# A change to a kernel

A Trainium2 kernel in raw Bass. Each change is traced through the code before it is run; then its result is given, and at the end why.

## The inputs

From the reference program:

~~~python
D_MODEL = 1024
BATCH = 1
SEQ = 256
DEPTH = 1
HEAD_DIM = 64
ROT_DIM = HEAD_DIM // 4
ROPE_THETA = 500000.0
N_HEADS_A = 8
MOBA_BLOCK = 256
MOBA_TOPK = 3
MOBA_CHUNK = 64
DIL_PAIRS = ((128, 1), (512, 4), (2048, 16))
HEADS_PER_GROUP_B = 4
N_HEADS_B = HEADS_PER_GROUP_B * len(DIL_PAIRS)
WIDTH_A = N_HEADS_A * HEAD_DIM
WIDTH_B = N_HEADS_B * HEAD_DIM
WIDTH_B_OUT = HEADS_PER_GROUP_B * HEAD_DIM
IN_COLS = 3 * WIDTH_A + 3 * WIDTH_B + 2 * D_MODEL
N_EXPERTS = 32
TOP_K = 4
D_FF = D_MODEL
SWIGLU_LIMIT = 7.0
SWIGLU_ALPHA = 1.702
EXPERT_BLOCK = 128
NORM_EPS = 1e-5
kernel_name = "moba_dilated_gated_moe_hybrid"
_drawn_inputs = setup_inputs
def setup_inputs(seed: int = 0) -> dict:
    key = jax.random.key(seed)
    ks = jax.random.split(key, 20)
    f32 = jnp.float32
    nrm = lambda k, shape, s: jax.random.normal(k, shape, f32) * s
    L, D, E, F = DEPTH, D_MODEL, N_EXPERTS, D_FF
    return {
        "x": nrm(ks[0], (BATCH, SEQ, D), 1.0),
        "ln_mix_g": 1.0 + nrm(ks[1], (L, D), 0.02),
        "w_in": nrm(ks[2], (L, D, IN_COLS), D ** -0.5),
        "b_gate_a": nrm(ks[3], (L, D), 0.02),
        "b_gate_b": nrm(ks[4], (L, D), 0.02),
        "w_o_a": nrm(ks[5], (L, WIDTH_A, D), WIDTH_A ** -0.5),
        "w_o_b": nrm(ks[6], (L, WIDTH_B_OUT, D), WIDTH_B_OUT ** -0.5),
        "w_out": nrm(ks[7], (L, D, D), D ** -0.5),
        "ln_ffn_g": 1.0 + nrm(ks[8], (L, D), 0.02),
        "w_router": nrm(ks[9], (L, D, E), D ** -0.5),
        "b_router": nrm(ks[10], (L, E), 0.01),
        "w_gate": nrm(ks[11], (L, E, D, F), D ** -0.5),
        "b_gate": nrm(ks[12], (L, E, F), 0.01),
        "w_up": nrm(ks[13], (L, E, D, F), D ** -0.5),
        "b_up": nrm(ks[14], (L, E, F), 0.01),
        "w_down": nrm(ks[15], (L, E, F, D), F ** -0.5),
        "b_down": nrm(ks[16], (L, E, D), 0.01),
        "ln_final_g": 1.0 + nrm(ks[17], (D,), 0.02),
    }
def setup_inputs(seed=0):
    import zlib
    import numpy as np
    out = dict(_drawn_inputs(seed))
    spreads = {}
    factors = {'b_gate_a': 8.0,
     'b_gate_b': 21.472,
     'b_gate': 23.994,
     'b_up': 34.946,
     'b_down': 22.798,
     'ln_final_g': 23.799,
     'ln_mix_g': 2.675,
     'b_router': 3.093}
    for name, (base, spread) in spreads.items():
        noise = np.random.default_rng([zlib.crc32(name.encode()), seed]).standard_normal(out[name].shape)
        drawn = base * np.exp(spread * noise) if base else spread * noise
        out[name] = __import__('jax').numpy.asarray(drawn.astype(out[name].dtype))
    for name, factor in factors.items():
        out[name] = (out[name] * factor).astype(out[name].dtype)
    return out
~~~

## The kernel

This version passes the check below. Parts that the changes do not touch are left out, as marked.

~~~python
from contextlib import ExitStack
import concourse.bass as bass
from concourse import mybir
P = 128
D = 1024
KT = D // P
SEQ = 256
NB = SEQ // P
HD = 64
HEADS_A = 8
HEADS_G = 4
DILATIONS = (1, 4, 16)
BAND = 128
NG = len(DILATIONS)
WIDTH_A = HEADS_A * HD
WIDTH_B = NG * HEADS_G * HD
QKV = 3 * WIDTH_A + 3 * WIDTH_B
ROT = 16
SCALE = HD ** -0.5
EPS = 1e-5
E = 32
TOP_K = 4
SLOTS = 64
MAX_OVER = SEQ * TOP_K // (SLOTS + 1)
PIECES = 6
RING = 10
RUN = 4
PARTS = 4
LIMIT = 7.0
ALPHA = 1.702
FAR = 4096.0
HIDE = -1.0e30
# ... lines 33 to 36 left out
ALU = mybir.AluOpType
ACT = mybir.ActivationFunctionType
AX = mybir.AxisListType
CHUNK = 512
QK_CHUNKS = {0: 0, 1: 4, 3: 8, 4: 12, 5: 16}
V_CHUNKS = {2: (0, 512), 6: (512, 512), 7: (1024, 256)}
GATE_CHUNK0 = 8
N_CHUNKS = 12
CHUNK_COL = [0, 512, 1024, 1536, 2048, 2560, 3072, 3584, 3840, 4352, 4864, 5376]
QA, KA, QB, KB = 0, 4, 8, 14
C_ID, C_TRI, C_ONE, C_IOTA, C_EID, C_COS, C_SIN, C_PAIR = 0, 128, 256, 384, 448, 449, 481, 513
N_CONST = 577
MASK_A = [(0, 128), (128, 256)]
MASK_B = [(384, 384), (768, 768)]
N_MASK = 1536
# ... lines 52 to 75 left out
            at = MASK_B[b][0] + g * keys
            m[:, at:at + keys][(back >= 0) & (back % dil == 0) & (back <= dil * BAND)] = 0.0
    return c, m
def layer(nc, x, ln_mix_g, w_in, b_gate_a, b_gate_b, w_o_a, w_o_b, w_out, ln_ffn_g, w_router, b_router,
          w_gate, b_gate, w_up, b_up, w_down, b_down, ln_final_g, consts, masks, out):
    ctx = ExitStack()
    def sb(name, shape, dt=F32):
        return ctx.enter_context(nc.sbuf_tensor(name, shape, dt))
    def sem(name):
        return ctx.enter_context(nc.semaphore(name))
    with ctx:
        wg_at = nc.sbuf_base + (-nc.sbuf_base) % 32
        wg = sb("wg", [P, KT, D])
        wu = sb("wu", [P, KT, D])
        wd = sb("wd", [P, KT, D])
        slots = [wu[:, 0:4, :], wu[:, 4:8, :], wd[:, 0:4, :], wd[:, 4:8, :]]
        slots = [s.rearrange("p a f -> p (a f)").rearrange("p (k c) -> p k c", c=CHUNK) for s in slots]
        w_hi = nc.alloc_sbuf_tensor_at("w_hi", [P, 2, KT, CHUNK], F32R, offset=wg_at)
        w_lo = nc.alloc_sbuf_tensor_at("w_lo", [P, 4, KT, CHUNK], F32R, offset=wg_at + KT * D * 4)
        woa = wu[:, 0:4, :]
        wob = wu[:, 4:6, :]
        wo_hi, wo_lo = [t[:, 0:2].rearrange("p s k c -> p (s k c)").rearrange("p (k n) -> p k n", n=D) for t in (w_hi, w_lo)]
        wo = wd
        xs = sb("xs", [P, NB, D])
        xn_at = nc.sbuf_base + (-nc.sbuf_base) % 32
        xn = sb("xn", [P, NB, D])
        h_t = sb("h_t", [P, KT, SEQ])
        h_lo = nc.alloc_sbuf_tensor_at("h_lo", [P, NB, KT, P], F32R, offset=xn_at)
        h_hi = nc.alloc_sbuf_tensor_at("h_hi", [P, NB, KT, P], F32R, offset=xn_at + NB * D * 4)
        o_hi, o_lo = [t[:].rearrange("p b k t -> p (b k t)").rearrange("p (k t) -> p k t", t=SEQ) for t in (h_hi, h_lo)]
        attn = sb("attn", [P, 20 * SEQ + N_MASK])
        qk_t = attn[:, 0:20 * SEQ].rearrange("p (k t) -> p k t", t=SEQ)
        msk = attn[:, 20 * SEQ:20 * SEQ + N_MASK]
        mix_t = qk_t[:, 0:8, :]
        gates_at = nc.sbuf_base + (-nc.sbuf_base) % 32
        gates = sb("gates", [P, 2, KT, SEQ])
        o_t = sb("o_t", [P, 6, SEQ])
        work_at = nc.sbuf_base + (-nc.sbuf_base) % 32
        work = sb("work", [P, 4608])
        v_tok = sb("v_tok", [P, NB, 1280])
        slot_wv = nc.alloc_sbuf_tensor_at("slot_wv", [P, RUN, D], F32, offset=work_at + 2560 * 4)
        slot_xh = nc.alloc_sbuf_tensor_at("slot_xh", [P, RUN, D], F32, offset=xn_at)
        slot_gt = nc.alloc_sbuf_tensor_at("slot_gt", [P, RUN, D], F32, offset=gates_at)
        stage = [work[:, 0:512], work[:, 512:1024]]
        rot_a = work[:, 1024:1152]
        rot_b = work[:, 1152:1280]
        probs = [work[:, 0:768], work[:, 768:1536]]
        masked = [work[:, 1536:2304], work[:, 2304:3072]]
        p_t = [work[:, 3072:3840], work[:, 3840:4608]]
        cst = sb("cst", [P, N_CONST])
        rows = sb("rows", [24, P])
        rows_at = nc.sbuf_base + (-nc.sbuf_base) % 32
        rows_f = sb("rows_f", [2, RUN * P])
        cols = sb("cols", [P, 32])
        bias_at = nc.sbuf_base + (-nc.sbuf_base) % 32
        bias_raw = sb("bias_raw", [P, 2, 512])
        bias_tab = nc.alloc_sbuf_tensor_at("bias_tab", [P, 2, 512], F32R, offset=bias_at)
        w_rt = sb("w_rt", [P, KT, E])
        b_rt = sb("b_rt", [P, E])
        stat = sb("stat", [P, 64])
        ring = [attn[:, 8 * SEQ:24 * SEQ].rearrange("p (k c) -> p k c", c=D), slot_wv]
        ring += [t[:, 4 * j:4 * j + 4, :] for t in (wg, wu) for j in range(2)]
        ring += [slot_gt, wd[:, 0:4, :], wd[:, 4:8, :], slot_xh]
        y_out, g_fin = ring[0][:, 0:NB, :], ring[8][:, 0, :]
        def every_fourth(ap, r):
            return ap[:, :].rearrange("p (c r) -> p r c", r=RUN)[:, r, :]
        x_rows, g_act, sig = work[:, 1792:2304], v_tok[:, 1, 768:1280], attn[:, 24 * SEQ:26 * SEQ]
        a_rows = nc.alloc_sbuf_tensor_at("a_rows", [P, 512], F32, offset=rows_at)[:]
        u_act = a_rows
        y_bufs = [attn[:, 0:D], attn[:, D:2 * D]]
# ... lines 146 to 149 left out
        sel = work[:, 0:128].rearrange("p (b c) -> p b c", c=SLOTS)
        pick_bias = nc.alloc_sbuf_tensor_at("pick_bias", [P, 2 * SLOTS], F32R, offset=work_at + 128 * 4)
        bias_hi = nc.alloc_sbuf_tensor_at("bias_hi", [P, 2, 512], F32R, offset=gates_at)
        sel_p = work[:, 1536:1792].rearrange("p (b c) -> p b c", c=2 * SLOTS)
        iota_o = work[:, 256:320]
# ... lines 155 to 168 left out
        ps = ctx.enter_context(nc.psum_tensor("ps", [P, 8, 512], F32))
        G, U, X, DN, Y = 0, 1, 2, 3, 4
        PROJ = ((0, 1), (4, 5))
        MIX = (0, 1, 6, 7)
        PV = 7
        SCORES = ((3, 2), (5, 4), (3, 2), (5, 4), (3, 2), (3, 5), (3, 2), (3, 5))
        LATE = (5, 6, 7)
        COPIED_BEFORE = (0, 0, 2, 4, 6, 9, 11, 13)
        ident = cst[:, C_ID:C_ID + P]
        tri = cst[:, C_TRI:C_TRI + P]
        ones = cst[:, C_ONE:C_ONE + P]
        iota = cst[:, C_IOTA:C_IOTA + 64]
        pairs_id = cst[:, C_PAIR:C_PAIR + 64].rearrange("p (h e) -> p h e", e=E)
        ld_x = [sem(f"ld_x{b}") for b in range(NB)]
        ld_mix, ld_cst, ld_msk, ld_rows, ld_small = sem("ld_mix"), sem("ld_cst"), sem("ld_msk"), sem("ld_rows"), sem("ld_small")
        ld_first = [sem(f"ld_first{q}") for q in range(PARTS)]
        ld_chunk = [sem(f"ld_chunk{s}") for s in range(4)]
        ld_wo, ld_wout, ld_gfin, ld_bdn = sem("ld_wo"), sem("ld_wout"), sem("ld_gfin"), sem("ld_bdn")
        ld_ring = [sem(f"ld_ring{s}") for s in range(RING)]
        wo_used = sem("wo_used")
        o_hi_ready, o_lo_ready = sem("o_hi_ready"), sem("o_lo_ready")
        oproj_done, wout_done = sem("oproj_done"), sem("wout_done")
        sq_act = sem("sq_act")
        sq_done, var_ready, rstd_ready, xn_ready = sem("sq_done"), sem("var_ready"), sem("rstd_ready"), sem("xn_ready")
        neg_half = sem("neg_half")
        rows_turned, cols_ready = sem("rows_turned"), sem("cols_ready")
        x_turned, h_ready, h_lo_ready = sem("x_turned"), sem("h_ready"), sem("h_lo_ready")
        hi_ready, lo_ready = sem("hi_ready"), sem("lo_ready")
        proj_done, proj_read = sem("proj_done"), sem("proj_read")
        rot_step, rotated = sem("rot_step"), sem("rotated")
        qk_turned, qk_ready = sem("qk_turned"), sem("qk_ready")
        scored, soft_step, row_max, exp_done, probs_ready = sem("scored"), sem("soft_step"), sem("row_max"), sem("exp_done"), sem("probs_ready")
        p_turned, p_ready = sem("p_turned"), sem("p_ready")
        pv_done, o_ready = sem("pv_done"), sem("o_ready")
        gate_done, gate_read = sem("gate_done"), sem("gate_read")
        gates_ready = sem("gates_ready")
        mix_step, mix_ready = sem("mix_step"), sem("mix_ready")
        res_ready = sem("res_ready")
        ld_bias, bias_hi_ready, bias_lo_ready = sem("ld_bias"), sem("bias_hi_ready"), sem("bias_lo_ready")
        logit_done, rt_step = sem("logit_done"), sem("rt_step")
        rt_exp_in, rt_exp = sem("rt_exp_in"), sem("rt_exp")
        chosen_ready, prob_ready = sem("chosen_ready"), sem("prob_ready")
        pos_done, prob_turned, prob_t_ready = sem("pos_done"), sem("prob_turned"), sem("prob_t_ready")
        count_done, nov_ready, ostart_done, tab_ready, tab_done, over_ready = (
            sem("count_done"), sem("nov_ready"), sem("ostart_done"), sem("tab_ready"), sem("tab_done"), sem("over_ready"))
        pieces_used = sem("pieces_used")
        pick_ready = sem("pick_ready")
        sel_ready, gathered, x_rows_ready = sem("sel_ready"), sem("gathered"), sem("x_rows_ready")
        xg_turned, xg_ready = sem("xg_turned"), sem("xg_ready")
        g_ready, sig_done, act_ready = sem("g_ready"), sem("sig_done"), sem("act_ready")
        sel_step, g_step, u_step, selp_step = sem("sel_step"), sem("g_step"), sem("u_step"), sem("selp_step")
        a_turned, a_t_ready, y_ready = sem("a_turned"), sem("a_t_ready"), sem("y_ready")
        selp_ready, sel_turned, sel_t_ready = sem("selp_ready"), sem("sel_turned"), sem("sel_t_ready")
        combined = sem("combined")
        fin_sum = sem("fin_sum")
        fin_step, fin_ready, stored = sem("fin_step"), sem("fin_ready"), sem("stored")
        x_v = x[0].rearrange("(b p) d -> b p d", p=P)
        out_v = out[0].rearrange("(b p) d -> b p d", p=P)
        win_v = w_in[0].rearrange("(k p) n -> p k n", p=P)
        row_v = [t[0].rearrange("(k p) -> k p", p=P) for t in (ln_mix_g, b_gate_a, b_gate_b)]
        expert_v = [t[0].rearrange("e (j p r) f -> e j p r f", p=P, r=RUN) for t in (w_gate, w_up, w_down)]
        units = [("a", h, None) for h in range(HEADS_A)]
        units += [("b", 2 * q + j, b) for q in range(HEADS_G // 2) for b in range(NB) for j in range(2)]
        N_UNITS = len(units)
        def unit_rows(u):
            kind, h, b = units[u]
            if kind == "a":
                return [(0, 0, 128, MASK_A[0][0]), (1, 128, 256, MASK_A[1][0])]
            return [(b, 0, MASK_B[b][1], MASK_B[b][0])]
        def unit_blocks(u):
            kind, h, b = units[u]
            if kind == "a":
                return [(0, 0, 0, HD * h, True, True), (1, 128, 0, HD * h, True, False),
                        (1, 256, 1, HD * h, False, True)]
            last = NG * (b + 1) - 1
            return [(b, P * (g * (b + 1) + kb), kb, WIDTH_A + HD * (HEADS_G * g + h),
                     g == 0 and kb == 0, g * (b + 1) + kb == last) for g in range(NG) for kb in range(b + 1)]
        def unit_out(u):
            kind, h, b = units[u]
            return (h // 2 if kind == "a" else 4 + h // 2), h % 2
        def width(u):
            return len(unit_blocks(u)) * P
        def parts_after(u):
            return [(GATE_CHUNK0 + 1 + u // 4, q) for q in ((0,), (1,), (2, 3), ())[u % 4]]
# ... lines 253 to 258 left out
            def chunk(c):
                if c >= 4:
                    sp.wait_ge(proj_done, NB * (c - 3))
                n = V_CHUNKS[c][1] if c in V_CHUNKS else CHUNK
                sp.dma_start(slots[c % 4][:, :, 0:n], win_v[:, :, CHUNK_COL[c]:CHUNK_COL[c] + n])\
                  .then_inc(ld_chunk[c % 4], 16)
            def piece(n, e):
                m, j = n % PIECES // 2, n % 2
                sp.dma_start(ring[n % RING][:], expert_v[m][e, j]).then_inc(ld_ring[n % RING], 16)
# ... lines 268 to 331 left out
        def _(pool):
            pool.memset(stat[:, 60:62], -0.5).then_inc(neg_half, 1)
            pool.wait_ge(neg_half, 1)
            for n in range(3 * NB):
                pool.wait_ge(var_ready, n + 1)
                pool.tensor_tensor(stat[:, 12 + n:13 + n], stat[:, 6 + n:7 + n], stat[:, 60:61], ALU.pow)\
                    .then_inc(rstd_ready, 1)
        @block.scalar
        def _(act):
            act.dma_start(rows[0:8, :], row_v[0]).then_inc(ld_mix, 16)
            def split_hi(c, q):
                n = V_CHUNKS[c][1] if c in V_CHUNKS else CHUNK
                act.activation(w_hi[:, c % 2, 2 * q:2 * q + 2, 0:n], slots[c % 4][:, 2 * q:2 * q + 2, 0:n], ACT.Copy)\
                   .then_inc(hi_ready, 1)
            def chunk_loaded(c):
                if c == N_CHUNKS:
                    act.wait_ge(ld_wo, 32)
                else:
                    act.wait_ge(ld_chunk[c % 4], 16 * (c // 4 + (c % 4 > 0)))
            def split_hi_chunk(c):
                chunk_loaded(c)
                for q in range(PARTS):
                    split_hi(c, q)
            for q in range(PARTS):
                act.wait_ge(ld_first[q], 16)
                split_hi(0, q)
            act.wait_ge(ld_x[1], 16)
            act.activation(work[:, 1024:2048], xs[:, 1, :], ACT.Square, accum_out=stat[:, 1:2]).then_inc(sq_act, 1)
            split_hi_chunk(1)
            qk_seen = 0
            for c in range(8):
                for b in range(NB):
                    act.wait_ge(proj_done, NB * c + b + 1)
                    if c in QK_CHUNKS:
                        if qk_seen >= 2:
                            act.wait_ge(qk_turned, qk_seen - 1)
                        act.activation(stage[b], ps[:, PROJ[c % 2][b], :], ACT.Copy).then_inc(proj_read, 1)
                        qk_seen += 1
                    else:
                        at, n = V_CHUNKS[c]
                        act.activation(v_tok[:, b, at:at + n], ps[:, PROJ[c % 2][b], 0:n], ACT.Copy).then_inc(proj_read, 1)
                if c + 2 <= GATE_CHUNK0:
                    split_hi_chunk(c + 2)
            def evac_gate(t):
                act.wait_ge(gate_done, t + 1)
                act.activation(gates[:, t // 8, t % 8, :], ps[:, t % 2, 0:SEQ], ACT.Identity,
                               bias=cols[:, 8 + t:9 + t]).then_inc(gate_read, 1)
            def exps(u):
                for n, (b, at, w, _m) in enumerate(unit_rows(u)):
                    s = n_soft[u] + n
                    act.wait_ge(row_max, s + 1)
                    act.activation(probs[u % 2][:, at:at + w], masked[u % 2][:, at:at + w], ACT.Exp,
                                   bias=stat[:, 20 + (s % 4):21 + (s % 4)], scale=SCALE,
                                   accum_out=stat[:, 24 + (s % 4):25 + (s % 4)]).then_inc(exp_done, 1)
            def evac_o(t):
                act.wait_ge(pv_done, tile_end[t] + 1)
                act.activation(o_t[:, t, :], ps[:, PV, SEQ * (t % 2):SEQ * (t % 2) + SEQ], ACT.Copy).then_inc(o_ready, 1)
            act.wait_ge(ld_bias, 16 * 8)
            act.activation(bias_hi[2 * E:P], bias_raw[2 * E:P], ACT.Copy).then_inc(bias_hi_ready, 1)
            act.activation(bias_tab[0:2 * E], bias_raw[0:2 * E], ACT.Copy).then_inc(bias_hi_ready, 1)
            act.wait_ge(cols_ready, 2)
            act.wait_ge(bias_lo_ready, 1)
            tiles_out = 0
            for u in range(N_UNITS):
                if u >= 2:
                    act.wait_ge(p_turned, u - 1)
                exps(u)
                evac_gate(u)
                for c, q in parts_after(u):
                    if q == 0:
                        chunk_loaded(c)
                        act.wait_ge(gate_done, 4 * (c - GATE_CHUNK0 - 1))
                    split_hi(c, q)
                while tiles_out < len(tile_end) and 2 * tile_end[tiles_out] + 2 <= u - 1:
                    evac_o(tiles_out)
                    tiles_out += 1
            def split_o(t0, t1):
                act.wait_ge(o_ready, t1)
                act.activation(o_hi[:, t0:t1, :], o_t[:, t0:t1, :], ACT.Copy).then_inc(o_hi_ready, 1)
            act.wait_ge(gate_done, 16)
            split_o(0, 5)
# ... lines 413 to 415 left out
            split_o(5, 6)
            act.wait_ge(gate_read, 16)
            for v in (gates[:, :, 0:2, :], gates[:, :, 2:KT, :]):
                act.activation(v, v, ACT.Sigmoid).then_inc(gates_ready, 1)
            for b in range(NB):
                act.wait_ge(rt_exp_in, b + 1)
                act.activation(top_e[:, 4 * b:4 * b + 4], top_v[:, 8 * b:8 * b + 4], ACT.Exp,
                               bias=stat[:, 30 + b:31 + b], accum_out=stat[:, 32 + b:33 + b]).then_inc(rt_exp, 1)
            def item_sigmoid(n):
                act.wait_ge(g_ready, n + 1)
                act.activation(sig, g_act, ACT.Sigmoid, scale=ALPHA).then_inc(sig_done, 1)
            def turned_selection(pairs, bank=DN):
                act.wait_ge(sel_turned, pairs)
                act.activation(sel_t, ps[:, bank, 0:SEQ], ACT.Copy).then_inc(sel_t_ready, 1)
            def gathered_out(n):
                act.wait_ge(gathered, n + 1)
                act.activation(x_rows, ps[:, X, :], ACT.Copy).then_inc(x_rows_ready, 1)
            def turned_activation(n):
                act.wait_ge(a_turned, n + 1)
                act.activation(a_t.rearrange("p (h j) c -> p j h c", h=2),
                               ps[:, G, :].rearrange("p (j h c) -> p j h c", h=2, c=SLOTS), ACT.Copy)\
                   .then_inc(a_t_ready, 1)
            def item_out(n, side, y_pair):
                act.wait_ge(pieces_used, n * PIECES + 6)
                for h in range(2):
                    act.activation(y_pair[SLOTS * side:SLOTS * side + SLOTS, 512 * h:512 * h + 512],
                                   ps[SLOTS * h:SLOTS * h + SLOTS, DN, :], ACT.Copy).then_inc(y_ready, 1)
            def pair(i, first=False, last=False):
                for side in range(2):
                    n = i * 2 + side
                    item_sigmoid(n)
                    if not (last and side):
                        gathered_out(n + 1)
                    if side == 0 and not first:
                        turned_selection(i)
                    if last and side:
                        turned_selection(E // 2, bank=X)
                    turned_activation(n)
                    item_out(n, side, y_bufs[i % 2])
            gathered_out(0)
            act.wait_ge(prob_turned, 1)
            act.activation(prob_t, ps[0:E, DN, 0:SEQ], ACT.Copy).then_inc(prob_t_ready, 1)
            pair(0, first=True)
            for i in range(1, E // 2 - 1):
                pair(i)
            pair(E // 2 - 1, last=True)
            act.wait_ge(over_ready, 1)
            count = act.value_load(over_i[0:1, 16:17], min_val=0, max_val=MAX_OVER)
# ... lines 464 to 478 left out
        def _(pe):
            def turn(out_ap, in_ap):
                n = in_ap.shape[0]
                return pe.transpose(out_ap, in_ap, ident[0:n, 0:n])
# ... lines 483 to 485 left out
            def turn_input(b):
                pe.wait_ge(xn_ready, b + 1)
                for h in range(2):
                    for k in range(4):
                        mm = turn(ps[:, 2 + 2 * b + h, P * k:P * k + P], xn[:, b, P * (4 * h + k):P * (4 * h + k) + P])
                    mm.then_inc(x_turned, 1)
            qk_turns = 0
            def turn_qk(c):
                nonlocal qk_turns
                for b in range(NB):
                    pe.wait_ge(rotated, qk_turns + 1)
                    if qk_turns >= 2:
                        pe.wait_ge(qk_ready, qk_turns - 1)
                    for k in range(4):
                        mm = turn(ps[:, 2 + b, P * k:P * k + P], stage[b][:, P * k:P * k + P])
                    mm.then_inc(qk_turned, 1)
                    qk_turns += 1
            def lo_by_hi(c, b, bank, n, last=False):
                pe.wait_ge(h_lo_ready, 2 * (b + 1))
                for k in range(KT):
                    mm = pe.matmul(ps[:, bank, 0:n], h_lo[:, b, k, :], w_hi[:, c % 2, k, 0:n],
                                   start=False, stop=(last and k == KT - 1))
                return mm
            def hi_by_lo(c, b, bank, n, last=False):
                for k in range(KT):
                    if k % 2 == 0:
                        pe.wait_ge(lo_ready, PARTS * c + k // 2 + 1)
                    mm = pe.matmul(ps[:, bank, 0:n], h_hi[:, b, k, :], w_lo[:, c % 4, k, 0:n],
                                   start=False, stop=(last and k == KT - 1))
                return mm
            for c in range(8):
# ... lines 517 to 524 left out
                for b in range(NB):
# ... lines 526 to 530 left out
                    for k in range(KT):
                        if k % 4 == 0:
                            pe.wait_ge(h_ready, 2 * b + k // 4 + 1)
                        if k % 2 == 0:
                            pe.wait_ge(hi_ready, PARTS * c + k // 2 + 1)
                        pe.matmul(ps[:, bank, 0:n], h_hi[:, b, k, :], w_hi[:, c % 2, k, 0:n], start=(k == 0), stop=False)
                    if b == 0:
                        lo_by_hi(c, b, bank, n)
                        if c == 0:
                            turn_input(1)
                        mm = hi_by_lo(c, b, bank, n, last=True)
                    else:
                        hi_by_lo(c, b, bank, n)
                        mm = lo_by_hi(c, b, bank, n, last=True)
                    mm.then_inc(proj_done, 1)
                if c >= 1 and (c - 1) in QK_CHUNKS:
# ... lines 547 to 557 left out
                for g in range(NG):
                    hh = HEADS_G * g + h
                    r = HD * (hh % 2)
                    q, k = qk_t[r:r + HD, QB + hh // 2, :], qk_t[r:r + HD, KB + hh // 2, :]
                    at = g * keys
                    parts.append((ps[:, base + at // 512, at % 512:at % 512 + keys], q[:, P * b:P * b + P], k[:, 0:keys]))
                return parts
            def scores(q):
                if COPIED_BEFORE[q]:
                    pe.wait_ge(p_ready, COPIED_BEFORE[q])
                elif q == 1:
                    pe.wait_ge(proj_read, NB * 8)
                for even, odd in zip(score_parts(2 * q), score_parts(2 * q + 1)):
                    for out_ap, lhs, rhs in (even, odd):
                        mm = pe.matmul(out_ap, lhs, rhs, start=True, stop=True)
                mm.then_inc(scored, 1)
            def gate_tile(t):
                c = GATE_CHUNK0 + t // 4
                if t % 4 == 0:
                    pe.wait_ge(hi_ready, PARTS * (c + 1))
                    pe.wait_ge(lo_ready, PARTS * (c + 1))
                if t >= 2:
                    pe.wait_ge(gate_read, t - 1)
                elif t == 0:
                    pe.wait_ge(proj_read, NB * 7)
                cut = slice(P * (t % 4), P * (t % 4) + P)
                for k in range(KT):
                    pe.matmul(ps[:, t % 2, 0:SEQ], w_hi[:, c % 2, k, cut], h_hi[:, :, k, :], start=(k == 0), stop=False)
                    pe.matmul(ps[:, t % 2, 0:SEQ], w_hi[:, c % 2, k, cut], h_lo[:, :, k, :], start=False, stop=False)
                    mm = pe.matmul(ps[:, t % 2, 0:SEQ], w_lo[:, c % 4, k, cut], h_hi[:, :, k, :],
                                   start=False, stop=(k == KT - 1))
                mm.then_inc(gate_done, 1)
            def turn_probs(u):
                base = SCORES[u // 2][u % 2]
                pe.wait_ge(probs_ready, n_soft[u + 1])
                for (_b, at, _k, _v, _f, _l) in unit_blocks(u):
                    mm = turn(ps[:, base + at // 512, at % 512:at % 512 + P], probs[u % 2][:, at:at + P])
                mm.then_inc(p_turned, 1)
            def weigh_values(q):
                t = unit_out(2 * q)[0]
                pe.wait_ge(p_ready, 2 * q + 2)
                if t >= 1:
                    pe.wait_ge(o_ready, t)
                for n in range(len(unit_blocks(2 * q))):
                    for u in (2 * q, 2 * q + 1):
                        (b, at, kb, v, first, last) = unit_blocks(u)[n]
                        half = unit_out(u)[1]
                        at_t = SEQ * (t % 2) + P * b
                        mm = pe.matmul(ps[HD * half:HD * half + HD, PV, at_t:at_t + P],
                                       v_tok[:, kb, v:v + HD], p_t[u % 2][:, at:at + P], start=first, stop=last,
                                       skip_group_check=True)
                mm.then_inc(pv_done, 1)
            pe.wait_ge(qk_ready, 10)
            pe.wait_ge(cols_ready, 2)
            scores(0)
            for q in range(N_UNITS // 2):
                gate_tile(2 * q)
                if q + 1 < N_UNITS // 2 and q + 1 not in LATE:
# ... lines 616 to 624 left out
            def mixer_product(m, tiles, columns):
                for k in tiles:
                    pe.matmul(ps[:, MIX[m % 4], columns], wo_hi[:, k, P * m:P * m + P], o_hi[:, k, :],
                              start=(k == tiles[0]), stop=False)
                    pe.matmul(ps[:, MIX[m % 4], columns], wo_hi[:, k, P * m:P * m + P], o_lo[:, k, :], start=False, stop=False)
                    mm = pe.matmul(ps[:, MIX[m % 4], columns], wo_lo[:, k, P * m:P * m + P], o_hi[:, k, :],
                                   start=False, stop=(k == tiles[-1]))
                return mm
            def mixer_a(m):
                if m < 2:
                    pe.wait_ge(gate_read, 15 + m)
                elif m >= 4:
                    pe.wait_ge(mix_ready, m - 3)
                mixer_product(m, range(0, 4), slice(0, SEQ))
            pe.wait_ge(lo_ready, PARTS * (N_CHUNKS + 1))
            pe.wait_ge(o_lo_ready, 1)
            mixer_a(0)
            for m in range(KT):
# ... lines 643 to 646 left out
                if m == 0:
                    pe.wait_ge(lo_ready, PARTS * (N_CHUNKS + 1) + 2)
                    pe.wait_ge(o_lo_ready, 2)
                mixer_product(m, range(4, 6), slice(SEQ, 2 * SEQ)).then_inc(oproj_done, 1)
            pe.wait_ge(ld_wout, 32)
            def out_product(b, h, ks=range(KT)):
                for k in ks:
                    if b == 0 and h == 0:
                        pe.wait_ge(mix_ready, k + 1)
                    mm = pe.matmul(ps[:, 2 + 2 * b + h, :], mix_t[:, k, P * b:P * b + P],
                                   wo[:, k, 512 * h:512 * h + 512], start=(k == 0), stop=(k == KT - 1))
                    if (b, h) == (1, 1) and k % 4 == 3:
                        mm.then_inc(wo_used, 1)
                if k == KT - 1 and (b, h) != (1, 1):
                    mm.then_inc(wout_done, 1)
            def turn_residual(b, h):
                pe.wait_ge(res_ready, 2 * b + h + 1)
                if b == 1:
                    pe.wait_ge(h_ready, 4 + h + 1)
                for k in range(4):
                    mm = turn(ps[:, 6 + h, P * k:P * k + P], every_fourth(xs[:, b, 512 * h:512 * h + 512], k))
                mm.then_inc(x_turned, 1)
            def logits_of(b, ks=range(KT)):
                for k in ks:
                    if k % 4 == 0:
                        pe.wait_ge(h_ready, 4 + 2 * b + k // 4 + 1)
                    mm = pe.matmul(ps[:, b, 0:E], h_t[:, k, P * b:P * b + P], w_rt[:, k, :],
                                   start=(k == 0), stop=(k == KT - 1))
                if k == KT - 1:
                    mm.then_inc(logit_done, 1)
# ... lines 677 to 695 left out
            pe.wait_ge(chosen_ready, 1)
            pe.matmul(ps[:, X, 0:E], tri, chosen[:, 0, :], start=True, stop=True)
            pe.matmul(ps[:, X, E:2 * E], ones, chosen[:, 0, :], start=True, stop=False)
            pe.wait_ge(chosen_ready, 2)
            pe.matmul(ps[:, X, E:2 * E], tri, chosen[:, 1, :], start=False, stop=True).then_inc(pos_done, 1)
            for b in range(NB):
                mm = pe.matmul(ps[0:E, G, 0:1], chosen[:, b, :], ones[:, 0:1], start=(b == 0), stop=(b == NB - 1))
            mm.then_inc(count_done, 1)
            def gather(n):
                pe.wait_ge(sel_ready, n + 1)
                for b in range(NB):
                    for h in range(2):
                        mm = pe.matmul(ps[SLOTS * h:SLOTS * h + SLOTS, X, :], sel[:, b, :],
                                       xs[:, b, 512 * h:512 * h + 512], start=(b == 0), stop=(b == NB - 1),
                                       skip_group_check=True)
                mm.then_inc(gathered, 1)
            def turn_rows(bank, rows_ap):
                for j in range(4):
                    mm = turn(ps[:, bank, P * j:P * j + P], every_fourth(rows_ap, j))
                return mm
            def turn_gathered(n):
                pe.wait_ge(x_rows_ready, n + 1)
                turn_rows(X, x_rows).then_inc(xg_turned, 1)
            def turn_activation(n):
                pe.wait_ge(act_ready, n + 1)
                turn_rows(G, a_rows).then_inc(a_turned, 1)
            def product(m, e, bank, lhs, bias=True, again=None):
                if bias:
                    if m == 0:
# ... lines 725 to 738 left out
            def down(n, again=None):
                product(2, n, DN, a_t, bias=False, again=again)
            def turn_selection(pairs, outputs, bank=DN):
                if bank == DN:
                    pe.wait_ge(y_ready, outputs)
                pe.wait_ge(selp_ready, pairs)
                for b in range(NB):
                    mm = turn(ps[:, bank, P * b:P * b + P], sel_p[:, b, :])
                mm.then_inc(sel_turned, 1)
            def combine(pairs, slots, y_pair, bs=range(NB)):
                pe.wait_ge(sel_t_ready, pairs)
                for b in bs:
                    for h in range(2):
                        mm = pe.matmul(ps[:, Y + 2 * b + h, :], sel_t[0:slots, P * b:P * b + P],
                                       y_pair[0:slots, 512 * h:512 * h + 512], start=False, stop=False,
                                       skip_group_check=True)
                        mm.then_inc(combined, 1)
# ... lines 756 to 762 left out
            pe.wait_ge(prob_t_ready, 1)
            pe.matmul(ps[0:E, DN, 0:1], tri[0:E, 0:E], tab[:, 32:33], start=True, stop=True).then_inc(ostart_done, 1)
            def pair(i, first=False, last=False):
                for side in range(2):
                    n = i * 2 + side
# ... lines 768 to 773 left out
                    if side == 0 and first:
                        pe.wait_ge(tab_ready, 1)
                        pe.matmul(ps[:, DN, 0:33], ones[0:E, :], tab[:, 0:33], start=True, stop=True).then_inc(tab_done, 1)
                    if not (last and side):
                        turn_gathered(n + 1)
# ... lines 779 to 815 left out
        def _(dve):
            def variance(n):
                dve.tensor_scalar(stat[:, 6 + n:7 + n], stat[:, n:n + 1], 1.0 / D, EPS, ALU.mult, ALU.add)\
                   .then_inc(var_ready, 1)
            def normalise(n, b):
                dve.wait_ge(rstd_ready, n + 1)
                dve.tensor_scalar(xn[:, b, :], xs[:, b, :], stat[:, 12 + n:13 + n], None, ALU.mult)\
                   .then_inc(xn_ready, 1)
            dve.wait_ge(ld_x[0], 16)
            dve.tensor_tensor_reduce(work[:, 0:1024], xs[:, 0, :], xs[:, 0, :], 1.0, 0.0, ALU.mult, ALU.add,
                                     stat[:, 0:1]).then_inc(sq_done, 1)
            dve.wait_ge(sq_done, 1)
            variance(0)
            normalise(0, 0)
            dve.wait_ge(rows_turned, 1)
            dve.tensor_copy(cols[:, 0:8], ps[:, 6, 0:8]).then_inc(cols_ready, 1)
            dve.wait_ge(cols_ready, 1)
            def spread(col, n):
                return col.rearrange("p (k a) -> p k a", a=1).broadcast_to([P, n[0], n[1]])
            def input_out(b):
                for h in range(2):
                    dve.wait_ge(x_turned, 2 * b + h + 1)
                    dve.tensor_tensor(h_hi[:, b, 4 * h:4 * h + 4, :],
                                      ps[:, 2 + 2 * b + h, :].rearrange("p (k t) -> p k t", t=P),
                                      spread(cols[:, 4 * h:4 * h + 4], (4, P)), ALU.mult).then_inc(h_ready, 1)
                for h in range(2):
                    dve.wait_ge(h_ready, 2 * b + h + 1)
                    for k in range(4 * h, 4 * h + 4):
                        ins = dve.scalar_tensor_tensor(h_lo[:, b, k, :], ps[:, 2 + 2 * b + h, P * (k % 4):P * (k % 4) + P],
                                                       cols[:, k:k + 1], h_hi[:, b, k, :], ALU.mult, ALU.subtract)
                    ins.then_inc(h_lo_ready, 1)
            def split_lo(c, q):
                n = V_CHUNKS[c][1] if c in V_CHUNKS else CHUNK
                dve.wait_ge(hi_ready, PARTS * c + q + 1)
                dve.tensor_tensor(w_lo[:, c % 4, 2 * q:2 * q + 2, 0:n], slots[c % 4][:, 2 * q:2 * q + 2, 0:n],
                                  w_hi[:, c % 2, 2 * q:2 * q + 2, 0:n], ALU.subtract).then_inc(lo_ready, 1)
            input_out(0)
            split_lo(0, 0)
# ... lines 854 to 863 left out
            def qk_out(c):
                nonlocal turned_out
                t0 = QK_CHUNKS[c]
                for b in range(NB):
                    dve.wait_ge(qk_turned, turned_out + 1)
                    dve.tensor_copy(qk_t[:, t0:t0 + 4, P * b:P * b + P],
                                    ps[:, 2 + b, :].rearrange("p (k t) -> p k t", t=P)).then_inc(qk_ready, 1)
                    turned_out += 1
            for c in range(8):
                for q in range(PARTS):
                    split_lo(c + 1, q)
                if c == 7:
                    dve.wait_ge(rows_turned, 2)
                    dve.tensor_copy(cols[:, 0:24], ps[:, 7, 0:24])
                    dve.tensor_copy(cols[:, 24:32].rearrange("p (j r) -> p r j", r=RUN),
                                    ps[:, 7, 24:32].rearrange("p (r j) -> p r j", r=RUN)).then_inc(cols_ready, 1)
                if c in QK_CHUNKS:
                    for b in range(NB):
# ... lines 882 to 895 left out
                        dve.wait_ge(rot_step, steps)
                        dve.tensor_tensor(s[:, :, 0:ROT], ra, rb, ALU.add).then_inc(rotated, 1)
                        seen += 1
                if c >= 1 and (c - 1) in QK_CHUNKS:
# ... lines 900 to 903 left out
            def row_maxima(u):
                nonlocal soft_steps
                base = SCORES[u // 2][u % 2]
                flat = ps[:, base:base + -(-width(u) // 512), :].rearrange("p a c -> p (a c)")
                dve.wait_ge(scored, u // 2 + 1)
                if u >= 2:
                    dve.wait_ge(exp_done, n_soft[u - 1])
                if u >= 1:
                    dve.wait_ge(row_max, n_soft[u])
                for n, (b, at, w, mk) in enumerate(unit_rows(u)):
                    s = n_soft[u] + n
                    dve.tensor_tensor_reduce(masked[u % 2][:, at:at + w], flat[:, at:at + w], msk[:, mk:mk + w],
                                             1.0, HIDE, ALU.add, ALU.max, stat[:, 28 + n:29 + n]).then_inc(soft_step, 1)
                    soft_steps += 1
                    dve.wait_ge(soft_step, soft_steps)
                    if s >= 4:
                        dve.wait_ge(exp_done, s - 3)
                    dve.tensor_scalar(stat[:, 20 + (s % 4):21 + (s % 4)], stat[:, 28 + n:29 + n], -SCALE, None, ALU.mult)\
                       .then_inc(row_max, 1)
            def divide(u):
                nonlocal soft_steps
                for n, (b, at, w, _m) in enumerate(unit_rows(u)):
                    s = n_soft[u] + n
                    dve.wait_ge(exp_done, s + 1)
                    dve.reciprocal(stat[:, 34 + (s % 4):35 + (s % 4)], stat[:, 24 + (s % 4):25 + (s % 4)]).then_inc(soft_step, 1)
                    soft_steps += 1
                    dve.wait_ge(soft_step, soft_steps)
                    pr = probs[u % 2][:, at:at + w]
                    dve.tensor_scalar(pr, pr, stat[:, 34 + (s % 4):35 + (s % 4)], None, ALU.mult).then_inc(probs_ready, 1)
            def probs_out(u):
                base = SCORES[u // 2][u % 2]
                w = width(u)
                dve.wait_ge(p_turned, u + 1)
                if u >= 2:
                    dve.wait_ge(pv_done, u // 2)
                dve.tensor_copy(p_t[u % 2][:, 0:w], ps[:, base:base + -(-w // 512), :].rearrange("p a c -> p (a c)")[:, 0:w])\
                   .then_inc(p_ready, 1)
            dve.wait_ge(bias_hi_ready, 1)
            dve.tensor_tensor(bias_tab[2 * E:P], bias_raw[2 * E:P], bias_hi[2 * E:P], ALU.subtract).then_inc(bias_lo_ready, 1)
            row_maxima(0)
            row_maxima(1)
            for u in range(N_UNITS):
                divide(u)
                if u % 2 and u // 2 + 1 in LATE:
                    row_maxima(u + 1)
                elif u // 2 + 1 < N_UNITS // 2 and u // 2 + 1 not in LATE:
                    row_maxima(u + 2)
                for c, q in parts_after(u):
                    split_lo(c, q)
                probs_out(u)
                if u % 2 and u // 2 + 1 in LATE:
                    row_maxima(u + 2)
            def split_o(n, t0, t1):
                dve.wait_ge(o_hi_ready, n)
                dve.tensor_tensor(o_lo[:, t0:t1, :], o_t[:, t0:t1, :], o_hi[:, t0:t1, :], ALU.subtract)\
                   .then_inc(o_lo_ready, 1)
            dve.wait_ge(gate_done, 16)
            split_o(1, 0, 5)
            split_lo(N_CHUNKS + 1, 0)
            split_lo(N_CHUNKS + 1, 1)
            split_o(2, 5, 6)
            for m in range(KT):
                dve.wait_ge(gates_ready, 1 if m < 2 else 2)
                dve.wait_ge(oproj_done, m + 1)
                ta, tb = work[:, 512 * (m % 2):512 * (m % 2) + 256], work[:, 512 * (m % 2) + 256:512 * (m % 2) + 512]
                dve.tensor_tensor(ta, ps[:, MIX[m % 4], 0:SEQ], gates[:, 0, m, :], ALU.mult).then_inc(mix_step, 1)
                dve.tensor_tensor(tb, ps[:, MIX[m % 4], SEQ:2 * SEQ], gates[:, 1, m, :], ALU.mult).then_inc(mix_step, 1)
                dve.wait_ge(mix_step, 2 * m + 2)
                dve.tensor_tensor(mix_t[:, m, :], ta, tb, ALU.add).then_inc(mix_ready, 1)
            dve.wait_ge(mix_ready, KT)
            rt = 0
            def step(ins):
                nonlocal rt
                rt += 1
                ins.then_inc(rt_step, 1)
                dve.wait_ge(rt_step, rt)
            def residual(b, h):
                q = slice(512 * h, 512 * h + 512)
                if (b, h) == (1, 1):
                    dve.wait_ge(wo_used, 2)
                else:
                    dve.wait_ge(wout_done, 2 * b + h + 1)
                dve.tensor_tensor(xs[:, b, q], xs[:, b, q], ps[:, 2 + 2 * b + h, :], ALU.add).then_inc(res_ready, 1)
                dve.wait_ge(res_ready, 2 * b + h + 1)
            def squares(b, h):
                q = slice(512 * h, 512 * h + 512)
                step(dve.tensor_tensor_reduce(work[:, 1536 + 512 * h:2048 + 512 * h], xs[:, b, q], xs[:, b, q], 1.0, 0.0,
                                              ALU.mult, ALU.add, stat[:, 44 + 2 * b + h:45 + 2 * b + h]))
            def residual_norm(b):
                step(dve.tensor_tensor(stat[:, 2 + b:3 + b], stat[:, 44 + 2 * b:45 + 2 * b],
                                       stat[:, 45 + 2 * b:46 + 2 * b], ALU.add))
                variance(NB + b)
            def turned_residual(b, h):
                dve.wait_ge(x_turned, 4 + 2 * b + h + 1)
                dve.tensor_tensor(h_t[:, 4 * h:4 * h + 4, P * b:P * b + P],
                                  ps[:, 6 + h, :].rearrange("p (k t) -> p k t", t=P),
                                  spread(cols[:, 24 + 4 * h:24 + 4 * h + 4], (4, P)), ALU.mult).then_inc(h_ready, 1)
            def choose(b):
                dve.wait_ge(logit_done, b + 1)
                dve.wait_ge(rstd_ready, NB + b + 1)
                lg, tv = logits[:, b, :], top_v[:, 8 * b:8 * b + 8]
                step(dve.scalar_tensor_tensor(lg, ps[:, b, 0:E], stat[:, 14 + b:15 + b], b_rt[:], ALU.mult, ALU.add))
                step(dve.max(tv, lg))
                dve.tensor_scalar(stat[:, 30 + b:31 + b], tv[:, 0:1], -1.0, None, ALU.mult).then_inc(rt_exp_in, 1)
                step(dve.max_index(top_i[:, b, :], tv, lg))
                step(dve.tensor_copy(top_f[:, 4 * b:4 * b + 4], top_i[:, b, 0:4]))
                step(dve.tensor_tensor(pick[b], iota[:, 0:E].rearrange("p (a e) -> p a e", a=1).broadcast_to([P, TOP_K, E]),
                                       spread(top_f[:, 4 * b:4 * b + 4], (TOP_K, E)), ALU.is_equal))
                dve.tensor_reduce(chosen[:, b, :], pick[b].rearrange("p k e -> p e k"), AX.X, ALU.add).then_inc(chosen_ready, 1)
            def weigh(b):
                dve.wait_ge(rt_exp, b + 1)
                step(dve.reciprocal(stat[:, 40 + b:41 + b], stat[:, 32 + b:33 + b]))
                step(dve.tensor_scalar(top_e[:, 4 * b:4 * b + 4], top_e[:, 4 * b:4 * b + 4], stat[:, 40 + b:41 + b], None, ALU.mult))
                if b:
                    dve.wait_ge(prob_ready, b)
                step(dve.tensor_tensor(pick_p, pick[b], spread(top_e[:, 4 * b:4 * b + 4], (TOP_K, E)), ALU.mult))
                dve.tensor_reduce(prob[:, b, :], pick_p.rearrange("p k e -> p e k"), AX.X, ALU.add).then_inc(prob_ready, 1)
            residual(0, 0)
            squares(0, 0)
# ... lines 1023 to 1036 left out
            def pick_biases(e):
                dve.tensor_copy(pick_bias[:].rearrange("p (h c) -> p h c", c=SLOTS),
                                pairs_id[:, :, bass.ds(e, 1)].broadcast_to([P, 2, SLOTS])).then_inc(pick_ready, 1)
            dve.wait_ge(chosen_ready, 2)
            step(dve.tensor_scalar(pos, chosen, FAR, -FAR, ALU.mult, ALU.add))
            pick_biases(0)
            dve.wait_ge(pos_done, 1)
            step(dve.tensor_tensor(pos, pos, ps[:, X, 0:2 * E].rearrange("p (b e) -> p b e", e=E), ALU.add))
            gain = cols[:, 24:32].rearrange("p (h j a) -> p j h a", h=2, a=1).broadcast_to([P, 4, 2, SLOTS])
            rstd_b = stat[:, 14:16].rearrange("p (b a) -> p b a", a=1).broadcast_to([P, NB, SLOTS])
            iota_b = iota.rearrange("p (a c) -> p a c", a=1).broadcast_to([P, NB, SLOTS])
            def at_expert(tab_ap, e):
                return tab_ap[:, :, bass.ds(e, 1)].broadcast_to([P, NB, SLOTS])
            def select(n, e, slot_ids=iota_b):
                dve.tensor_tensor(sel, slot_ids, at_expert(pos, e), ALU.is_equal).then_inc(sel_step, 1)
                dve.wait_ge(sel_step, n + 1)
                dve.tensor_tensor(sel, sel, rstd_b, ALU.mult).then_inc(sel_ready, 1)
            def select_p(steps, side, e, slot_ids=iota_b):
                half = sel_p[:, :, SLOTS * side:SLOTS * side + SLOTS]
                dve.tensor_tensor(half, slot_ids, at_expert(pos, e), ALU.is_equal).then_inc(selp_step, 1)
                dve.wait_ge(selp_step, steps)
                return dve.tensor_tensor(half, half, at_expert(prob, e), ALU.mult)
            def select_pair(i):
                for side in range(2):
                    ins = select_p(i * 2 + (side + 1), side, i * 2 + side)
                ins.then_inc(selp_ready, 1)
            def gathered_out(n):
                dve.wait_ge(xg_turned, n + 1)
                dve.tensor_tensor(x_g.rearrange("p (h j) c -> p j h c", h=2),
                                  ps[:, X, :].rearrange("p (j h c) -> p j h c", h=2, c=SLOTS),
                                  gain, ALU.mult).then_inc(xg_ready, 1)
            def gate_part(n):
                dve.wait_ge(pieces_used, n * PIECES + 2)
                dve.tensor_scalar(g_act, ps[:, G, :], LIMIT, None, ALU.min).then_inc(g_ready, 1)
                dve.wait_ge(sig_done, n + 1)
                dve.tensor_tensor(g_act, g_act, sig, ALU.mult).then_inc(g_step, 1)
            def up_part(n):
                dve.wait_ge(pieces_used, n * PIECES + 4)
                dve.tensor_scalar(u_act, ps[:, U, :], LIMIT, -LIMIT, ALU.min, ALU.max).then_inc(u_step, 1)
                dve.wait_ge(u_step, n + 1)
                dve.wait_ge(g_step, n + 1)
                dve.scalar_tensor_tensor(a_rows, u_act, 1.0, g_act, ALU.add, ALU.mult).then_inc(act_ready, 1)
            select(0, 0)
            weigh(0)
# ... lines 1081 to 1085 left out
            step(dve.tensor_scalar(tab[:, 35:36], cnt, float(3 * SLOTS), None, ALU.is_gt))
            dve.tensor_reduce(tab[:, 32:33], tab[:, 33:36], AX.X, ALU.add).then_inc(nov_ready, 1)
            dve.wait_ge(nov_ready, 1)
            gathered_out(0)
# ... lines 1090 to 1097 left out
            def overflow_out():
                dve.wait_ge(tab_done, 1)
                step(dve.tensor_copy(offs, ps[:, DN, 0:16]))
                dve.tensor_copy(over_i[0:1, 0:17], ps[0:1, DN, 16:33]).then_inc(over_ready, 1)
            def pair(i, first=False, last=False):
                for side in range(2):
                    n = i * 2 + side
# ... lines 1105 to 1139 left out
            for n in range(2 * NB):
                b, h = divmod(n, 2)
                half = xs[:, b, 512 * h:512 * h + 512]
                dve.wait_ge(combined, (count + E // 2) * 4 - (2 * NB - 1 - n))
                dve.tensor_tensor(half, half, ps[:, Y + n, :], ALU.add).then_inc(res_ready, 1)
            dve.wait_ge(ld_gfin, 16)
            for b in range(NB):
# ... lines 1147 to 1156 left out
_INS = ["x", "ln_mix_g", "w_in", "b_gate_a", "b_gate_b", "w_o_a", "w_o_b", "w_out", "ln_ffn_g", "w_router", "b_router",
        "w_gate", "b_gate", "w_up", "b_up", "w_down", "b_down", "ln_final_g"]
def kernel(**inputs):
# ... lines 1160 to 1167 left out
    for name, a in given.items():
        arrays[f"in_{name}_dram"] = a
        args.append(nc.dram_tensor(f"in_{name}_dram", a.shape, _mybir.dt.from_np(a.dtype), kind="ExternalInput").ap())
    out = nc.dram_tensor("out_dram", (1, SEQ, D), _mybir.dt.float32, kind="ExternalOutput").ap()
# ... lines 1172 to 1175 left out
~~~

## The check

Each version is built for the chip and then run in the instruction-level simulator with its race detector on. The run must end, and the outputs must be finite and agree with the reference within bounds. A version can fail by a data race, a semaphore race, a deadlock, NaN or inf, wrong values, a read of memory that it has not written, or a refusal by the build. The simulator fills memory that was never written with NaN and refuses most reads of bytes that still belong to an earlier tile.

## Change 1, to the kernel above

~~~diff
--- before.py
+++ after.py
@@ -102,6 +102,7 @@
         h_t = sb("h_t", [P, KT, SEQ])
         h_lo = nc.alloc_sbuf_tensor_at("h_lo", [P, NB, KT, P], F32R, offset=xn_at)
         h_hi = nc.alloc_sbuf_tensor_at("h_hi", [P, NB, KT, P], F32R, offset=xn_at + NB * D * 4)
+        h_two = nc.alloc_sbuf_tensor_at("h_two", [P, 2, NB, KT, P], F32R, offset=xn_at)
         o_hi, o_lo = [t[:].rearrange("p b k t -> p (b k t)").rearrange("p (k t) -> p k t", t=SEQ) for t in (h_hi, h_lo)]
         attn = sb("attn", [P, 20 * SEQ + N_MASK])
         qk_t = attn[:, 0:20 * SEQ].rearrange("p (k t) -> p k t", t=SEQ)
@@ -200,6 +201,7 @@
         scored, soft_step, row_max, exp_done, probs_ready = sem("scored"), sem("soft_step"), sem("row_max"), sem("exp_done"), sem("probs_ready")
         p_turned, p_ready = sem("p_turned"), sem("p_ready")
         pv_done, o_ready = sem("pv_done"), sem("o_ready")
+        gate_half = sem("gate_half")
         gate_done, gate_read = sem("gate_done"), sem("gate_read")
         gates_ready = sem("gates_ready")
         mix_step, mix_ready = sem("mix_step"), sem("mix_ready")
@@ -375,7 +377,7 @@
             def evac_gate(t):
                 act.wait_ge(gate_done, t + 1)
                 act.activation(gates[:, t // 8, t % 8, :], ps[:, t % 2, 0:SEQ], ACT.Identity,
-                               bias=cols[:, 8 + t:9 + t]).then_inc(gate_read, 1)
+                               bias=cols[:, 8 + t:9 + t]).then_inc(gate_half, 1)
             def exps(u):
                 for n, (b, at, w, _m) in enumerate(unit_rows(u)):
                     s = n_soft[u] + n
@@ -582,10 +584,10 @@
                     pe.wait_ge(proj_read, NB * 7)
                 cut = slice(P * (t % 4), P * (t % 4) + P)
                 for k in range(KT):
-                    pe.matmul(ps[:, t % 2, 0:SEQ], w_hi[:, c % 2, k, cut], h_hi[:, :, k, :], start=(k == 0), stop=False)
-                    pe.matmul(ps[:, t % 2, 0:SEQ], w_hi[:, c % 2, k, cut], h_lo[:, :, k, :], start=False, stop=False)
-                    mm = pe.matmul(ps[:, t % 2, 0:SEQ], w_lo[:, c % 4, k, cut], h_hi[:, :, k, :],
-                                   start=False, stop=(k == KT - 1))
+                    pe.matmul(ps[:, t % 2, :], w_hi[:, c % 2, k, cut], h_two[:, :, :, k, :], start=(k == 0), stop=False,
+                              skip_group_check=True)
+                    mm = pe.matmul(ps[:, t % 2, SEQ:2 * SEQ], w_lo[:, c % 4, k, cut], h_hi[:, :, k, :],
+                                   start=False, stop=(k == KT - 1), skip_group_check=True)
                 mm.then_inc(gate_done, 1)
             def turn_probs(u):
                 base = SCORES[u // 2][u % 2]
@@ -938,6 +940,9 @@
                     dve.wait_ge(pv_done, u // 2)
                 dve.tensor_copy(p_t[u % 2][:, 0:w], ps[:, base:base + -(-w // 512), :].rearrange("p a c -> p (a c)")[:, 0:w])\
                    .then_inc(p_ready, 1)
+            def gate_out(t):
+                dve.wait_ge(gate_half, t + 1)
+                dve.tensor_tensor(gates[:, t // 8, t % 8, :], gates[:, t // 8, t % 8, :], ps[:, t % 2, SEQ:2 * SEQ], ALU.add)                   .then_inc(gate_read, 1)
             dve.wait_ge(bias_hi_ready, 1)
             dve.tensor_tensor(bias_tab[2 * E:P], bias_raw[2 * E:P], bias_hi[2 * E:P], ALU.subtract).then_inc(bias_lo_ready, 1)
             row_maxima(0)
@@ -951,6 +956,7 @@
                 for c, q in parts_after(u):
                     split_lo(c, q)
                 probs_out(u)
+                gate_out(u)
                 if u % 2 and u // 2 + 1 in LATE:
                     row_maxima(u + 2)
             def split_o(n, t0, t1):
~~~

### Trace

1. The diff, hunk by hunk.
 - Hunk 1: a new F32R name `h_two` [P, 2, NB, KT, P] at `xn_at`, over the bytes of `h_lo` and `h_hi`.
 - Hunk 2: a new semaphore `gate_half`.
 - Hunk 3: `evac_gate` on ACT increments `gate_half` instead of `gate_read`.
 - Hunk 4: `gate_tile` issues one 512-column product with `h_two` and one 256-column product into `SEQ:2 * SEQ`, in banks 0 and 1.
 - Hunk 5: `gate_out(t)` on DVE waits for `gate_half`, adds PSUM columns 256..511 into `gates` and increments `gate_read`.
 - Hunk 6: `gate_out(u)` follows `probs_out(u)` in the unit loop.

2. Do the addresses of `h_two` match? `h_lo` starts at `xn_at` and takes 2*8*128*4 = 8192 bytes. `h_hi` starts at `xn_at + NB * D * 4`, which is also 8192. Index 0 of the first free dim of `h_two` has stride 2*8*128 = 2048 elements = 8192 bytes, so `h_two[:, 0]` is `h_lo` and `h_two[:, 1]` is `h_hi`, with the same inner order (b, k, t). No space is added.

3. Who writes those bytes before the first read? `input_out` on DVE writes `h_hi` with `h_ready` and `h_lo` with `h_lo_ready`. PE already passed `pe.wait_ge(h_lo_ready, 2 * (b + 1))` for b = 0 and 1 in `lo_by_hi`, and `h_ready` up to 4, before any gate tile. These writes are F32R typed. No instruction writes under the name `h_two`, though. The simulator judges memory by bytes, which are written. Whether the builder checks F32R producers by name is not shown, and the Trainium skill does not say. This stays a small risk of refusal.

4. When are the bytes overwritten? `o_hi` and `o_lo` reuse them. ACT has `act.wait_ge(gate_done, 16)` before `split_o(0, 5)`, and DVE has `dve.wait_ge(gate_done, 16)` before its own. The increment sits on the last matmul of a tile, and the skill page on TensorE says matmuls complete in program order, so all sixteen tiles have finished reading.

5. Is the wide matmul legal? `h_two[:, :, :, k, :]` is [128, 2, 2, 128], with steps 2048, 1024 and 1: 512 moving columns from dim 0 partitions. The output `ps[:, t % 2, :]` is 512 fp32 = 2 KiB, exactly one bank. Projections already use 512 F32R columns. The earlier code also paired a flat output with a [P, 2, P] operand. The two outer steps even fold into one, since 2*1024 = 2048.

6. Is the arithmetic right? Columns 0..255 receive w_hi*h_lo. Columns 256..511 receive w_hi*h_hi, plus w_lo*h_hi from the second matmul. Their sum is the old three-term product. At k = 0 the start flag clears the bank's bits and the 512 columns are overwritten with bits set; the w_lo product at k = 0 has start=False and adds. At k = 1..7 everything adds. No second start falls in the bank during the tile.

7. Columns 0..255 never see stop=True: the 512-wide product always has stop=False. Could the read be refused? The Trainium skill's PSUM page says the last flag has no observable effect, and both matmuls carry `skip_group_check=True`. `combine` in the passing kernel also accumulates with stop=False throughout under the same argument, and DVE then reads the result.

8. Do columns 256..511 of banks 0 and 1 hold anything live? Projection c = 6 used banks 0 and 1; `pe.wait_ge(proj_read, NB * 7)` = 14 at t = 0 covers both of its halves. c = 7 used banks 4 and 5. Scores use bases 2..5 with at most two banks (up to bank 6), and PV is 7. Nothing printed uses the upper halves during the loop.

9. PSUM reuse. Tile 0: PE increments `gate_done` to 1; ACT reads bank 0 columns 0..255, adds the bias, writes `gates[:, 0, 0, :]`, `gate_half` = 1; DVE waits for 1, reads bank 0 columns 256..511, `gate_read` = 1. Tile 2 waits for `gate_read` >= 1, tile 9 for 8, tile 15 for 14. So ACT and DVE never touch one bank together here, and PE rewrites a bank only after both reads. While DVE reads bank 0, PE may write bank 1, which is another bank.

10. Later readers of `gate_read`: `mixer_a(0)` waits for 15 (tile 14, bank 0), `mixer_a(1)` for 16 (tile 15, bank 1), and ACT waits for 16 before the sigmoid. The counter now means that the sum is complete, so these gain the right meaning. All sixteen increments come from DVE alone, and all `gate_half` ones from ACT alone.

11. `bias_hi` lies over the start of `gates`. ACT waits for `bias_lo_ready` 1 before its loop, and DVE's reading subtraction precedes `gate_out(0)`. `gate_out` has one PSUM input and one SBUF input, fp32, with an SBUF output, which is legal. Its in-place use is elementwise on ACT-written data that `gate_half` guards.

12. Deadlock: does DVE's new wait close a cycle? `gate_out(u)` needs tile u and ACT past `exps(u)`. The exps are needed by `divide(u)` already. For u % 4 in 0, 1, 2 DVE's `split_lo` already waits for `hi_ready`, which ACT issues after `evac_gate(u)`, so DVE already depended on tile u even before `probs_out(u)`. For u = 3, 7, 11, 15 the dependence on ACT's `evac_gate(u)` is new but comes after `probs_out(u)`, so `weigh_values(q)`, waiting for `p_ready` 2q + 2, is not blocked by it.

13. The other direction: `gate_tile(t)` now needs `probs_out(t - 2)`, hence `turn_probs(t - 2)`. For t = 2: `turn_probs(0)` and `pv_done` 0. `scores(1)` has no `p_ready` wait. In iteration q = 1, `scores(2)` follows `gate_tile(2)` and waits for `p_ready` 2, so `turn_probs(1)` must already have been issued by then; tile 3 needs just `probs_out(1)`. In general `scores(q + 1)` demands `p_ready` 2q, which is exactly what tile 2q + 1 needs if that tile comes afterwards.

14. Late scores: at u = 9 DVE runs `row_maxima(10)` before `probs_out(9)` and `gate_out(9)`. Tile 10 needs `gate_out(8)`, ahead of that on DVE. Tile 11 needs `gate_out(9)`, so `scores(5)` and `turn_probs(9)` must precede it on PE. `scores(5)` waits for `p_ready` 9, which needs `gate_out(7)` and so tile 7. The exact placement lies in lines 616 to 624, left out. The last trip, tile 15, needs `gate_out(13)` with `scores(7)`, which waits for `p_ready` 13, behind `gate_out(11)`; no printed line forms a cycle.

15. ACT's `evac_o` waits for `pv_done` only for units two or more back, and comes after `evac_gate(u)`, so `gate_out(u)` never stands behind a same-unit value product. One more semaphore leaves the total below the 256 on the core, of which some are reserved.

16. Weighing: addresses, sums, flags, bank ownership and counters all agree. The riskiest new access is PE's rewrite of banks 0 and 1 after two readers; `dve.wait_ge(gate_half, t + 1)` with `gate_read` incremented behind it closes it. What remains is the unseen placement of PE's turns against gate tiles, and the read of F32R bytes under a name nobody writes. Neither yields a fault from the printed lines. The forecast is a pass.

Verdict before the run: it passes the check (chance of passing: 75 in 100).

### Result

The version read memory that it had not written, or went out of bounds.

~~~text
RuntimeError: Attempt to read data for sbuf tensor h_two_53 (id: 16) accessed memory that's potentially conflicting with
  - h_lo_51 (line 103, 
~~~

## Trying a fix

The message refuses a read through `h_two_53` (id 16) because the bytes conflict with `h_lo_51`. Line 103 is the allocation of `h_lo`, not the reading line; the rest is cut. `input_out` on DVE writes the bytes through `h_lo` and `h_hi`, and no instruction writes through `h_two`. The read comes from the wide product in `gate_tile`, whose operand is `h_two[:, :, :, k, :]`. The line of the change that sets this off is the third `alloc_sbuf_tensor_at`. Step 3 saw the unwritten name but held that bytes alone decide; the owner matters too. A repair must put writer and reader under one tensor. Making both halves views of `h_two` does so for `input_out`, the projections, the gates and `o_hi`/`o_lo` at once, without another copy.

~~~diff
--- before.py
+++ after.py
@@ -101,7 +101,6 @@
         xn = sb("xn", [P, NB, D])
         h_t = sb("h_t", [P, KT, SEQ])
-        h_lo = nc.alloc_sbuf_tensor_at("h_lo", [P, NB, KT, P], F32R, offset=xn_at)
-        h_hi = nc.alloc_sbuf_tensor_at("h_hi", [P, NB, KT, P], F32R, offset=xn_at + NB * D * 4)
         h_two = nc.alloc_sbuf_tensor_at("h_two", [P, 2, NB, KT, P], F32R, offset=xn_at)
+        h_lo, h_hi = h_two[:, 0, :, :, :], h_two[:, 1, :, :, :]
         o_hi, o_lo = [t[:].rearrange("p b k t -> p (b k t)").rearrange("p (k t) -> p k t", t=SEQ) for t in (h_hi, h_lo)]
         attn = sb("attn", [P, 20 * SEQ + N_MASK])
~~~

Every write and read of the two halves now goes through `h_two`, at the same addresses, so the named conflict is gone and no space or wait changes. The views keep four dims, and the code already applies `[:]`, integer indices and `rearrange` to views. `xn` and `h_t` still share the bytes, but were already overlaid piece by piece. Remaining risks are the never-stopped columns 0..255 before the mixer's products, and the order of PE in left-out lines; both look acceptable. Chance of passing: 82 in 100.

The patched version passed the check.

The try's words "the third `alloc_sbuf_tensor_at`" hold only among the names laid from `xn_at`: `w_hi` and `w_lo` are allocated that way earlier, so the one for `h_two` is the fifth in the kernel. The run confirms that writes and reads through one allocation satisfy the check, and that neither the never-stopped columns nor the order on PE fails it. The patched version was not run on a chip. Addresses, instructions and waits are those of the failing version, so the patch quiets the check while the program does the same as before. It gives up no overlap and no part of the change, and the printed code shows no other place to mend.

## Why change 1 failed

The rule comes from the stated check and the message: bytes have an owner in the simulator, and most reads through another tensor's name are refused even when the bytes are written and ordered. Before the change, the gate matmuls read `h_hi` and `h_lo` under the names that wrote them.

The failing version on a chip: not run.

The trace in hindsight. Step 3 went wrong. It noted "No instruction writes under the name `h_two`, though" and then answered it with "The simulator judges memory by bytes, which are written". That was assumed, and the stated check says otherwise: it refuses most reads of bytes that still belong to an earlier tile. The step also turned the doubt into a build risk about F32R producers, which is a different question.

The printed code shows the habit that obeys the rule: `wo_hi` and `wo_lo` are views of `w_hi` and `w_lo`, and `o_hi` and `o_lo` are views of `h_hi` and `h_lo`, so each shares its parent's tensor. Step 16 named the unwritten name again and still weighed it as no fault.

Step 13 has a smaller error. "In general `scores(q + 1)` demands `p_ready` 2q" fails for the late ones: `COPIED_BEFORE` gives 9, 11 and 13 for scores 5, 6 and 7, which is 2q + 1. The deadlock conclusion survives, since the patched version keeps the same waits and passed.

To carry over. When a change adds an `alloc_sbuf_tensor_at` name over bytes that other names write, check that each byte read through the new name was last written under that name; matching addresses and semaphores do not satisfy this simulator, while views of one allocation do.
